# A change to a kernel

A Trainium2 kernel in Tile for eight cores. Each change is traced through the code before it is run; then its result is given, and at the end why.

## The inputs

From the reference program:

~~~python
D_MODEL = 2048
BATCH = 1
SEQ = 512
DEPTH = 1
N_META = 16
CHUNK = 64
META_PAD = CHUNK - N_META
MLSTM_HEADS = 8
QK_HEAD_DIM = D_MODEL // 16
V_HEAD_DIM = D_MODEL // 8
D_QK = MLSTM_HEADS * QK_HEAD_DIM
D_V = MLSTM_HEADS * V_HEAD_DIM
D_CONV = D_MODEL
CONV_WIDTH = 31
PEER_HEADS = 8
PEER_KEYS = 128
PEER_EXPERTS = PEER_KEYS * PEER_KEYS
PEER_TOPK = 16
PEER_QDIM = 256
PEER_HALF = PEER_QDIM // 2
PEER_BLOCK = 128
FORGET_BIAS = 3.0
LOG_ZERO_GATE = -1.0e4
EPS = 1e-6
SEG_SIZES = (D_QK, D_QK, D_V, D_V, MLSTM_HEADS, MLSTM_HEADS, MLSTM_HEADS, MLSTM_HEADS, 2 * D_CONV, 2 * D_MODEL)
SPLIT_POINTS = tuple(sum(SEG_SIZES[:i + 1]) for i in range(len(SEG_SIZES) - 1))
D_IN_TOTAL = sum(SEG_SIZES)
kernel_name = 'hybrid_mlstm_conformer_peer_encoder'
_drawn_inputs = setup_float32
def setup_float32(seed: int = 0) -> dict:
    key = jax.random.key(0)
    ks = jax.random.split(key, 20)
    def nrm(kk, shape, scale):
        return jax.random.normal(kk, shape, jnp.float32) * scale
    f_f0 = SPLIT_POINTS[4]
    f_b0 = SPLIT_POINTS[6]
    b_in = nrm(ks[4], (DEPTH, D_IN_TOTAL), 0.02)
    b_in = b_in.at[:, f_f0:f_f0 + MLSTM_HEADS].add(FORGET_BIAS).at[:, f_b0:f_b0 + MLSTM_HEADS].add(FORGET_BIAS)
    return {
        'x': nrm(ks[0], (BATCH, SEQ, D_MODEL), 1.0),
        'meta_tokens': nrm(ks[1], (N_META, D_MODEL), 1.0),
        'norm1_w': 1.0 + nrm(ks[2], (DEPTH, D_MODEL), 0.02),
        'w_in': nrm(ks[3], (DEPTH, D_MODEL, D_IN_TOTAL), D_MODEL ** -0.5),
        'b_in': b_in,
        'mlstm_norm_w': 1.0 + nrm(ks[5], (DEPTH, D_V), 0.02),
        'w_mlstm_out': nrm(ks[6], (DEPTH, D_V, D_MODEL), D_V ** -0.5),
        'conv_w': nrm(ks[7], (DEPTH, CONV_WIDTH, D_CONV), CONV_WIDTH ** -0.5),
        'conv_b': nrm(ks[8], (DEPTH, D_CONV), 0.02),
        'conv_ln_w': 1.0 + nrm(ks[9], (DEPTH, D_CONV), 0.02),
        'conv_ln_b': nrm(ks[10], (DEPTH, D_CONV), 0.02),
        'w_conv_out': nrm(ks[11], (DEPTH, D_CONV, D_MODEL), D_CONV ** -0.5),
        'b_conv_out': nrm(ks[12], (DEPTH, D_MODEL), 0.02),
        'w_o': nrm(ks[13], (DEPTH, D_MODEL, D_MODEL), D_MODEL ** -0.5),
        'norm2_w': 1.0 + nrm(ks[14], (DEPTH, D_MODEL), 0.02),
        'peer_w_q': nrm(ks[15], (DEPTH, D_MODEL, PEER_HEADS * PEER_QDIM), D_MODEL ** -0.5),
        'peer_sub_keys': nrm(ks[16], (DEPTH, 2, PEER_KEYS, PEER_HALF), PEER_HALF ** -0.5),
        'peer_u': nrm(ks[17], (DEPTH, PEER_EXPERTS, D_MODEL), D_MODEL ** -0.5),
        'peer_v': nrm(ks[18], (DEPTH, PEER_EXPERTS, D_MODEL), 0.5),
        'final_norm_w': 1.0 + nrm(ks[19], (D_MODEL,), 0.02),
    }
def setup_float32(seed=0):
    import zlib
    import numpy as np
    out = dict(_drawn_inputs(seed))
    spreads = {}
    factors = {}
    for name, (base, spread) in spreads.items():
        noise = np.random.default_rng([zlib.crc32(name.encode()), seed]).standard_normal(out[name].shape)
        drawn = base * np.exp(spread * noise) if base else spread * noise
        out[name] = jnp.asarray(drawn.astype(out[name].dtype))
    for name, factor in factors.items():
        out[name] = (out[name] * factor).astype(out[name].dtype)
    return out
def setup_inputs():
    return {k: jnp.asarray(v).astype(jnp.bfloat16) for k, v in setup_float32(0).items()}
~~~

## The kernel

This version passes the check below. Parts that the changes do not touch are left out, as marked.

~~~python
import concourse.bass as bass
from concourse import mybir
from concourse.kernels.custom_comms.mesh import tile_mesh_allgather_device, tile_mesh_alltoall_device
BF = mybir.dt.bfloat16
F32 = mybir.dt.float32
U16 = mybir.dt.uint16
A = mybir.AluOpType
AF = mybir.ActivationFunctionType
AX = mybir.AxisListType
ALL = ("core_a", "core_b", "hbm")
RG = [list(range(8))]
EPS = 1e-6
NM = 16
T = 512
TT = NM + T
D = 2048
KT = 16
OFF_Q, OFF_K, OFF_V, OFF_O, OFF_G4, OFF_A, OFF_GL, OFF_GA, OFF_GB = 0, 1024, 2048, 4096, 6144, 6176, 8224, 10272, 12320
def input_shard_spec():
    col = (None, None, ALL)
    vec = (None, ALL)
    return {
        "mlstm_norm_w": vec, "w_mlstm_out": col, "conv_w": col, "conv_b": vec, "conv_ln_w": vec,
        "conv_ln_b": vec, "w_conv_out": col, "b_conv_out": vec, "w_o": col, "norm2_w": vec,
        "x": (None, ALL, None), "peer_w_q": col, "peer_u": (None, ALL, None), "peer_v": (None, ALL, None),
    }
def kernel(tc, ins, outs):
    nc = tc.nc
    out = outs[0]
    pe, act, dve, pool, sp = nc.tensor, nc.scalar, nc.vector, nc.gpsimd, nc.sync
    pidS = sp.partition_id()
    pidV = dve.partition_id()
    P0 = tc.alloc_tile_pool(name="p0", bufs=1) if False else None
    import contextlib
    import itertools
    es = contextlib.ExitStack()
    P0 = es.enter_context(tc.sbuf_pool(name="p0", bufs=1))
    PS = es.enter_context(tc.psum_pool(name="ps", bufs=8))
    def bank(shape=(128, 512), dt=F32, name="bk"):
        return PS.tile(list(shape), dt, name=name, tag="bk")
    def sub(pool_, shape, dt, name, tag=None, bufs=None):
        kw = {}
        if tag:
            kw["tag"] = tag
        if bufs:
            kw["bufs"] = bufs
        return pool_.tile(list(shape), dt, name=name, **kw)
    ident = P0.tile([128, 128], BF, name="ident")
    identf = P0.tile([128, 128], F32, name="identf")
    onesb = P0.tile([128, 128], BF, name="onesb")
    onesf = P0.tile([128, 128], F32, name="onesf")
    selF = P0.tile([2, 128], F32, name="selF")
    selB = P0.tile([2, 128], F32, name="selB")
    epsc = P0.tile([128, 1], F32, name="epsc")
    mhalf = P0.tile([128, 1], F32, name="mhalf")
    cols = P0.tile([128, 26], F32, name="cols")
    cw = P0.tile([128, 2, 31], F32, name="cw")
    fwbc = P0.tile([128, 512], BF, name="fwbc")
    KTt = P0.tile([128, 2, 128], BF, name="KTt")
    ssum = P0.tile([128, 32], BF, name="ssum")
    qsel = P0.tile([128, 128], F32, name="qsel")
    sel24 = P0.tile([24, 128], BF, name="sel24")
    iotab = P0.tile([128, 128], BF, name="iotab")
    bif = P0.tile([2, 2], F32, name="bif")
    uv = [None] * 4
    ET = mybir.EngineType
    es_m = contextlib.ExitStack()
    es_m.enter_context(tc.manual_schedule(engines={ET.PE, ET.Activation, ET.DVE, ET.Pool, ET.SP}))
    bon2 = qsel
    bon3 = P0.tile([128, 128], F32, name="bon3")
    PW = es.enter_context(tc.sbuf_pool(name="puv", bufs=1, side="right"))
    def agbuf(name):
        return PA.tile([128, 8, 512], BF, name=name, tag="ag", bufs=3)
    def uvbuf(name, shape):
        return PW.tile(shape, BF, name=name, tag="uv", bufs=4)
    es1 = contextlib.ExitStack()
    P1 = es1.enter_context(tc.sbuf_pool(name="p1", bufs=1))
    xoR = P1.tile([128, 8, 2, 64], BF, name="xoR")
    xw = P1.tile([128, 2, 512], F32, name="xw")
    uTh = [P1.tile([128, 8, 2, 4, 64], BF, name=f"uT{g}") for g in range(2)]
    uM = P1.tile([128, KT, NM], BF, name="uM")
    gr = P1.tile([2, 8, 2, 64], F32, name="gr")
    def wbuf(name):
        return P1.tile([128, KT, 256], BF, name=name, tag="w", bufs=3)
    def proj(wt, c0, n=128, meta=False, gs=range(2), pm0=None):
        pm = pm0 or bank((128, 512))
        for g in (gs if len(gs) < 2 else (1, 0)):
            for k in range(8):
                kk = 8 * (k // 4) + 4 * g + k % 4
                pe.matmul(pm[0:n, :].rearrange("p (r t) -> p r t", t=64), lhsT=wt[:, kk, c0:c0 + n], rhs=uTh[g][:, :, k // 4, k % 4, :], start=(k == 0 and (g == 0 if len(gs) < 2 else g == 1)), stop=(k == 7 and (g == 1 if len(gs) < 2 else g == 0)), skip_group_check=True)
        return pm, (proj_meta(wt, c0, n) if meta else None)
    def proj_meta(wt, c0, n=128):
        pq = bank((128, NM))
        for k in range(KT):
            pe.matmul(pq[0:n, :], lhsT=wt[:, k, c0:c0 + n], rhs=uM[:, k, :], start=(k == 0), stop=(k == KT - 1))
        return pq
    w_in = ins["w_in"][0]
    def wslice(base, n):
        return w_in[:, bass.ds(pidS * n + base, n)].rearrange("(k p) n -> p k n", p=128)
    cq, ck, co, ca, cg, cga, cgb, ccb, clw, clb, cbo, cnw, cw2, cbv = 0, 1, 2, 4, 6, 8, 10, 12, 14, 16, 18, 20, 22, 24
    def col(c):
        return cols[:, c:c + 1]
    x = ins["x"][0]
    esE = contextlib.ExitStack()
    PE_ = esE.enter_context(tc.sbuf_pool(name="pe_", bufs=1, side="right", reuse_waits="tile"))
    with tc.sbuf_pool(name="px", bufs=1) as PX:
        bones = PX.tile([128, 128], F32, name="bones")
        xt = PX.tile([128, 1024], BF, name="xt")
        warm = PX.tile([128, 1], F32, name="warm")
        w1bc = PX.tile([128, 1024], BF, name="w1bc")
        mt = PX.tile([128, 256], BF, name="mt")
        wg32 = PX.tile([128, KT, 32], BF, name="wg32")
        rows = P1.tile([26, 128], BF, name="rows")
        big = P1.tile([2, 2], BF, name="big")
        cwr = P1.tile([31, 256], BF, name="cwr")
        skr = P1.tile([128, 2, 128], BF, name="skr")
        wgl = wbuf("wgl")
        wg = P1.tile([128, KT, 34], BF, name="wg")
        ssq = PX.tile([128, 6], F32, name="ssq")
        rst = PX.tile([128, 5], F32, name="rst")
        junk = PX.tile([128, 1024], BF, name="junk")
        xs = PX.tile([128, 1024], BF, name="xs")
        xm = PX.tile([128, 256], F32, name="xm")
        ux = PX.tile([128, KT, 64], BF, name="ux")
        uss = [PX.tile([128, 2, 4, 64], BF, name=f"us{g}") for g in range(2)]
        rowsN = PX.tile([16, 128], BF, name="rowsN")
        colsN = PX.tile([128, 16], F32, name="colsN")
        wgP = PX.tile([128, KT, 48], BF, name="wgP")
        gsb = PX.tile([16, 2, 64], F32, name="gsb")
        b_in = ins["b_in"]
        bb = b_in[0, OFF_A:OFF_A + 8192].rearrange("(s c) -> s c", c=2048)[:, bass.ds(pidS * 256, 256)]
        bg = b_in[0, OFF_G4:OFF_G4 + 32].rearrange("(d g h) -> d g h", d=2, g=2)
        for e in range(2):
            sp.dma_start(out=xt[64 * e:64 * e + 64, :], in_=x[:, 1024 * e:1024 * e + 1024])
        for e in range(2):
            sp.dma_start(out=w1bc[64 * e:64 * e + 64, :], in_=ins["norm1_w"][0:1, 1024 * e:1024 * e + 1024].broadcast_to([64, 1024]))
        sp.dma_start(out=wgl[:], in_=wslice(OFF_GL, 256))
        for s_ in range(4):
            sp.dma_start(out=rows[4 + 2 * s_:6 + 2 * s_, :], in_=bb[s_].rearrange("(a p) -> a p", p=128))
        sp.dma_start(out=rows[0:2, :], in_=b_in[0, OFF_Q:OFF_Q + 2048].rearrange("(s c) -> s c", c=1024)[:, bass.ds(pidS * 128, 128)])
        sp.dma_start(out=rows[2:4, :], in_=b_in[0, bass.ds(pidS * 256 + OFF_O, 256)].rearrange("(a p) -> a p", p=128))
        sp.dma_start(out=rows[24:26, :], in_=b_in[0, bass.ds(pidS * 256 + OFF_V, 256)].rearrange("(a p) -> a p", p=128))
        for g in range(2):
            sp.dma_start(out=big[:, g:g + 1], in_=bg[:, g, bass.ds(pidS, 1)])
        vecs = ("conv_b", "conv_ln_w", "conv_ln_b", "b_conv_out", "mlstm_norm_w", "norm2_w")
        for q_, nm in enumerate(vecs[3:]):
            sp.dma_start(out=rows[18 + 2 * q_:20 + 2 * q_, :], in_=ins[nm][0, :].rearrange("(a p) -> a p", p=128))
        sp.dma_start(out=cwr[:], in_=ins["conv_w"][0])
        sp.dma_start(out=skr[:], in_=ins["peer_sub_keys"][0].rearrange("h k d -> k h d"))
        dve.memset(mhalf[:], -0.5)
        dve.memset(onesf[:], 1.0)
        dve.memset(onesb[:], 1.0)
        dve.memset(epsc[:], EPS)
        dve.memset(wg[:], 0.0)
        dve.memset(wgP[:], 0.0)
        pool.affine_select(out=identf[:], in_=onesf[:], pattern=[[-1, 128]], base=0, channel_multiplier=1, compare_op=A.is_equal, fill=0.0)
        pool.affine_select(out=bon2[:], in_=onesf[:], pattern=[[-1, 128]], base=64, channel_multiplier=1, compare_op=A.is_equal, fill=0.0)
        pool.affine_select(out=bon3[:], in_=onesf[:], pattern=[[-1, 128]], base=-64, channel_multiplier=1, compare_op=A.is_equal, fill=0.0)
        pool.dma_start(out=mt[:], in_=ins["meta_tokens"][:, :].rearrange("t (e c) -> (t e) c", c=256))
        pool.dma_start(out=wg32[:], in_=w_in[:, OFF_G4:OFF_G4 + 32].rearrange("(k p) n -> p k n", p=128))
        dve.tensor_copy(out=ident[:], in_=identf[:])
        dve.tensor_tensor(out=bon2[:], in0=bon2[:], in1=bon3[:], op=A.add)
        dve.tensor_tensor(out=bon2[:], in0=bon2[:], in1=identf[:], op=A.add)
        pool.affine_select(out=bones[:].rearrange("p (t e) -> p t e", e=8), in_=onesf[:].rearrange("p (t e) -> p t e", e=8), pattern=[[-8, 16], [0, 8]], base=0, channel_multiplier=1, compare_op=A.is_ge, fill=0.0)
        pool.affine_select(out=bones[:].rearrange("p (t e) -> p t e", e=8), in_=bones[:].rearrange("p (t e) -> p t e", e=8), pattern=[[8, 16], [0, 8]], base=7, channel_multiplier=-1, compare_op=A.is_ge, fill=0.0)
        act.activation(out=warm[:], in_=mhalf[:], func=AF.Square)
        act.activation(out=junk[:], in_=xt[:], func=AF.Square, accum_out=ssq[:, 0:1])
        act.activation(out=junk[:, 0:256], in_=mt[:], func=AF.Square, accum_out=ssq[:, 4:5])
        act.dma_start(out=rowsN[:], in_=ins["norm1_w"][0, :].rearrange("(a p) -> a p", p=128))
        for q_, nm in enumerate(vecs[:3]):
            act.dma_start(out=rows[12 + 2 * q_:14 + 2 * q_, :], in_=ins[nm][0, :].rearrange("(a p) -> a p", p=128))
        for c_, bo in ((0, bon2), (4, bones)):
            mp = bank((128, 2))
            pe.matmul(mp[:, 0:1], lhsT=bo[:], rhs=ssq[:, c_:c_ + 1], start=True, stop=True)
            dve.tensor_scalar(out=ssq[:, c_ + 1:c_ + 2], in0=mp[:, 0:1], scalar1=1.0 / D, scalar2=EPS, op0=A.mult, op1=A.add)
            pool.tensor_tensor(out=rst[:, c_:c_ + 1], in0=ssq[:, c_ + 1:c_ + 2], in1=mhalf[:], op=A.pow)
        for g in range(2):
            h = slice(512 * g, 512 * g + 512)
            dve.scalar_tensor_tensor(out=xs[:, h], in0=xt[:, h], scalar=rst[:, 0:1], in1=w1bc[:, h], op0=A.mult, op1=A.mult)
        wgv = wg32[:].rearrange("p k (d g h) -> p k d g h", d=2, g=2)
        for g in range(2):
            pool.tensor_copy(out=wgP[:, :, 32 * g:32 * g + 16].rearrange("p k (h d) -> p k d h", d=2), in_=wgv[:, :, :, g, :])
        for g in range(2):
            pt = bank((128, 4, 128), BF)
            for kk in range(4):
                k = 4 * g + kk
                pe.transpose(out=pt[:, kk, :], in_=xs[:, 128 * k:128 * k + 128], identity=ident[:])
            for e in range(2):
                (act.copy if e == 0 else dve.tensor_copy)(out=uss[g][:, e], in_=pt[:, :, 64 * e:64 * e + 64])
        gps = bank((48, 64))
        for kk in range(KT):
            pe.matmul(gps[:], lhsT=wgP[:, kk, :], rhs=uss[kk // 4 % 2][:, kk // 8, kk % 4, :], start=(kk == 0), stop=(kk == KT - 1))
        for g in range(2):
            act.copy(out=gsb[:, g, :], in_=gps[32 * g:32 * g + 16, :])
        with tc.collective(replica_groups=RG, shared_outs=[uTh[0][:], uTh[1][:], gr[:]], sems=3) as cc_:
            inc = {}
            inc[0] = cc_.remote_dma_broadcast_einops(uTh[0][:], uss[0][:], remote_sem=cc_.sems[0], repeat="R p e k t -> S p R e k t")
            inc[2] = cc_.remote_dma_broadcast_einops(gr[:], gsb[:], remote_sem=cc_.sems[2], rearrange="R (S d) g t -> S d R g t")
            inc[1] = cc_.remote_dma_broadcast_einops(uTh[1][:], uss[1][:], remote_sem=cc_.sems[1], repeat="R p e k t -> S p R e k t")
            for g, dst in ((0, uTh[0]), (2, gr), (1, uTh[1])):
                cc_.wait_inc(cc_.sems[g], inc[g], acquire=[dst[:]])
        dve.tensor_scalar(out=xm[:], in0=mt[:], scalar1=rst[:, 4:5], scalar2=None, op0=A.mult)
        dve.tensor_copy(out=wg[:, :, 0:2], in_=wgv[:, :, :, 0, bass.ds(pidV, 1)].rearrange("p k d o -> p k (d o)"))
        dve.tensor_copy(out=wg[:, :, 32:34], in_=wgv[:, :, :, 1, bass.ds(pidV, 1)].rearrange("p k d o -> p k (d o)"))
        for g in range(2):
            pt = bank((128, 4, 128), BF)
            for kk in range(4):
                k = 4 * g + kk
                pe.transpose(out=pt[:, kk, :], in_=xt[:, 128 * k:128 * k + 128], identity=ident[:])
            (act.copy if g == 0 else dve.tensor_copy)(
                out=ux[:].rearrange("p (e k) t -> p e k t", e=2)[:, :, 4 * g:4 * g + 4, :],
                in_=pt[:].rearrange("p k (e t) -> p e k t", e=2),
            )
        ptm = bank((128, 2, 128))
        for h in range(2):
            pe.transpose(out=ptm[:, h, :], in_=xm[:, 128 * h:128 * h + 128], identity=identf[:])
        pt = bank((128, 16), BF)
        pe.transpose(out=pt[:], in_=rowsN[:], identity=ident[0:16, 0:16])
        dve.tensor_copy(out=colsN[:], in_=pt[:])
        dve.tensor_tensor(
            out=uM[:].rearrange("p (e h) t -> p e h t", h=2),
            in0=ptm[:].rearrange("p h (t e) -> p e h t", e=8),
            in1=colsN[:].rearrange("p (e h) -> p e h", h=2).unsqueeze(3).broadcast_to([128, 8, 2, NM]),
            op=A.mult,
        )
        act.activation(out=warm[:], in_=mhalf[:], func=AF.Softplus)
        pq = proj_meta(wg, 0, 34)
        pw = bank()
        for _ in range(5):
            pe.matmul(pw[:].rearrange("p (a b) -> p a b", a=4), lhsT=onesb[:], rhs=onesb[:].unsqueeze(1).broadcast_to([128, 4, 128]), start=True, stop=True)
        wa = wbuf("wa")
        wqk = wbuf("wqk")
        for w_ in (wa, wqk):
            pool.tensor_copy(out=w_[0:1, 0, 0:256], in_=uss[1][0:1, 0, :, :].rearrange("p a b -> p (a b)"))
        sp.dma_start(out=wa[:], in_=wslice(OFF_A, 256))
        sp.dma_start(out=wqk[:, :, 0:128], in_=wslice(OFF_Q, 128))
        sp.dma_start(out=wqk[:, :, 128:256], in_=wslice(OFF_K, 128))
        tile_mesh_alltoall_device(tc, xoR[:], ux[:], "R p (S a) t -> S p R a t", replica_groups=RG)
        dve.tensor_scalar(out=selF[:], in0=onesf[0:2, :], scalar1=-1.0, scalar2=None, op0=A.mult)
        pool.affine_select(out=selB[:], in_=selF[:], pattern=[[0, 128]], base=-1, channel_multiplier=1, compare_op=A.is_equal, fill=0.0)
        pool.affine_select(out=selF[:], in_=selF[:], pattern=[[0, 128]], base=0, channel_multiplier=1, compare_op=A.is_equal, fill=0.0)
        dve.tensor_copy(out=bif[:], in_=big[:])
        dve.tensor_scalar(out=bif[:, 1:2], in0=bif[:, 1:2], scalar1=-1.0, scalar2=None, op0=A.mult)
        def row(name):
            return PE_.tile([2, TT], F32, name=name, tag="row", bufs=6)
        Ir = row("Ir")
        nl = row("nl")
        act.activation(out=nl[:, 0:NM], in_=pq[32:34, :], func=AF.Softplus, scale=-1.0, bias=bif[:, 1:2])
        act.activation(out=nl[:, NM:TT].rearrange("p (r t) -> p r t", t=64), in_=gr[:, :, 1, :], func=AF.Softplus, scale=-1.0, bias=bif[:, 1:2])
        act.activation(out=Ir[:, 0:NM], in_=pq[0:2, :], func=AF.Identity, bias=bif[:, 0:1])
        act.activation(out=Ir[:, NM:TT].rearrange("p (r t) -> p r t", t=64), in_=gr[:, :, 0, :], func=AF.Identity, bias=bif[:, 0:1])
        RA = PE_.tile([128, TT], F32, name="RA")
        dve.memset(RA[:], 0.0)
        def scans(rev):
            d0 = 32 if rev else 0
            def v(t):
                return t[:, ::-1] if rev else t[:]
            Fc = row("Fc")
            dve.tensor_tensor_scan(out=v(Fc), data0=onesf[0:2, 0:1].broadcast_to([2, TT]), data1=v(nl), initial=0.0, op0=A.mult, op1=A.subtract)
            ar = RA[d0:d0 + 2, :]
            dve.tensor_tensor(out=ar, in0=Ir[:], in1=Fc[:], op=A.subtract)
            Mr = row("Mr")
            av = ar[:, ::-1] if rev else ar
            dve.tensor_tensor_scan(out=v(Mr), data0=av, data1=av, initial=0.0, op0=A.max, op1=A.max)
            dve.tensor_tensor(out=RA[64 + d0:66 + d0, :], in0=Fc[:], in1=Mr[:], op=A.add)
            return Mr
        sc_f = scans(False)
        lpm = [proj(wgl, 128 * a, 128, gs=[0])[0] for a in range(2)]
        pt = bank((128, 26), BF)
        pe.transpose(out=pt[:], in_=rows[:], identity=ident[0:26, 0:26])
        dve.tensor_copy(out=cols[:], in_=pt[:])
        pt = bank((128, 2, 32), BF)
        for a in range(2):
            pe.transpose(out=pt[:, a, 0:31], in_=cwr[:, 128 * a:128 * a + 128], identity=ident[0:31, 0:31])
        dve.tensor_copy(out=cw[:], in_=pt[:, :, 0:31])
    PM = es1.enter_context(tc.sbuf_pool(name="pm", bufs=1, reuse_waits="tile"))
    def f2k(name):
        return PM.tile([128, 512], F32, name=name, tag="f2k", bufs=6)
    def b1k(name, bufs=5):
        return PM.tile([128, 512], BF, name=name, tag="b1k", bufs=bufs)
    def load_u(j):
        uv[j] = uvbuf(f"ut{j}", [128, KT, 512])
        sp.dma_start_transpose(out=uv[j][:], in_=ins["peer_u"][0, 512 * j:512 * j + 512, :])
    load_u(0)
    wv = wbuf("wv")
    sp.dma_start(out=wv[:], in_=wslice(OFF_V, 256))
    load_u(1)
    wo_ = wbuf("wo_")
    sp.dma_start(out=wo_[:], in_=wslice(OFF_O, 256))
    load_u(2)
    load_u(3)
    wgb = wbuf("wgb")
    sp.dma_start(out=wgb[:], in_=wslice(OFF_GB, 256))
    NPE, NPO, NP0 = 5, 14, 5
    dgs = []
    for k in range(NPE):
        dg = PE_.tile([128, 128], BF, name="dg", tag="dg", bufs=NPE)
        pool.tensor_scalar(out=dg[:], in0=ident[:], scalar1=cw[:, 1, k:k + 1], scalar2=None, op0=A.mult)
        dgs.append(dg)
    c2 = [PM.tile([128, 512], F32, name=f"cc{a}") for a in range(2)]
    cps, sgs = [], []
    for a in range(2):
        cp = PE_.tile([128, TT + 30], BF, name="cp", tag="cp", bufs=2)
        dve.memset(cp[:, 0:15], 0.0)
        dve.memset(cp[:, 15 + TT:30 + TT], 0.0)
        cps.append(cp)
    def conv_gate(a):
        gm, gq = proj(wgl, 128 * a, 128, True, [1], lpm[a])
        sg = PE_.tile([128, TT], F32, name="sg", tag="sg", bufs=2)
        act.activation(out=sg[:, 0:NM], in_=gq[:], func=AF.Sigmoid, bias=col(cg + a))
        act.activation(out=sg[:, NM:TT], in_=gm[:], func=AF.Sigmoid, bias=col(cg + a))
        sgs.append(sg)
    def conv_in(a):
        am, aq = proj(wa, 128 * a, 128, True)
        cp = cps[a]
        return lambda: (
            dve.scalar_tensor_tensor(out=cp[:, 15:15 + NM], in0=aq[:], scalar=col(ca + a), in1=sgs[a][:, 0:NM], op0=A.add, op1=A.mult),
            dve.scalar_tensor_tensor(out=cp[:, 15 + NM:15 + TT], in0=am[:], scalar=col(ca + a), in1=sgs[a][:, NM:TT], op0=A.add, op1=A.mult),
        )
    conv_gate(0)
    sc_b = scans(True)
    ci0 = conv_in(0)
# ... lines 323 to 328 left out
    def pool_taps(a, ks):
        for k in ks:
            first = k == (0 if a == 0 else NPE)
            tp = c2[a] if first else f2k("tp")
            x_ = cps[a][:, NM + k:NM + k + 512]
            if first:
                act.activation(out=tp[:], in_=x_, func=AF.Identity, scale=cw[:, a, k:k + 1], bias=col(ccb + a))
            else:
                act.activation(out=tp[:], in_=x_, func=AF.Copy, scale=cw[:, a, k:k + 1])
                pool.tensor_tensor(out=c2[a][:], in0=c2[a][:], in1=tp[:], op=A.add)
    cB = f2k("cB")
    cB1 = f2k("cB1")
    def tap(a, k, ac, first=False):
        x_ = cps[a][:, NM + k:NM + k + 512]
        if first:
            dve.tensor_scalar(out=ac[:], in0=x_, scalar1=cw[:, a, k:k + 1], scalar2=None, op0=A.mult)
        else:
            dve.scalar_tensor_tensor(out=ac[:], in0=x_, scalar=cw[:, a, k:k + 1], in1=ac[:], op0=A.mult, op1=A.add)
    pool_taps(0, range(NP0))
    act.copy(out=KTt[:], in_=pkt[:])
    K1 = NPE + NPO
    for k in range(NP0, NP0 + 6):
        tap(0, k, cB, k == NP0)
    ci1()
    t1 = list(range(K1, 31))
    for n, k in enumerate(range(NP0 + 6, 31)):
        if t1:
            tap(1, t1[0], cB1, t1[0] == K1)
            t1.pop(0)
            tap(0, k, cB)
        else:
            tap(0, k, c2[0] if n % 2 else cB)
    assert not t1
    acol = P1.tile([128, 10], F32, name="acol")
    nb = {}
    emc = P1.tile([128, 8], F32, name="emc")
    LS = -0.5 * 4.852030263919617
    def gate_row(d, sel, Mr):
        pb = bank()
        pe.matmul(pb[:], lhsT=sel[:], rhs=Mr[:, NM:TT], start=True, stop=True)
        nbt = PE_.tile([128, 512], F32, name=f"nb{d}")
        act.copy(out=nbt[:], in_=pb[:])
        nb[d] = nbt
    qT = P1.tile([128, 512], BF, name="qT")
# ... lines 373 to 388 left out
    kTt = P1.tile([128, TT], BF, name="kTt")
# ... lines 390 to 398 left out
    def score(j):
        n, c0 = (128, NM + 128 * j) if j < 4 else (NM, 0)
        sps = bank()
        pe.matmul(sps[0:n, :], lhsT=kTt[:, c0:c0 + n], rhs=qT[:], start=True, stop=True)
        spsd[j] = sps
    def decay(j):
        n = 128 if j < 4 else NM
        sps = spsd[j]
        lo = 128 * j if j < 4 else 0
        df = f2k("df")
        act.activation(out=df[0:n, lo:512], in_=nb["f"][0:n, lo:512], func=AF.Exp, bias=acol[0:n, j:j + 1])
        if j < 4:
            pool.affine_select(out=df[:, lo:lo + 128], in_=df[:, lo:lo + 128], pattern=[[1, 128]], base=0, channel_multiplier=-1, compare_op=A.is_ge, fill=0.0)
        pf = PE_.tile([128, 512], BF, name="pf", tag="pf", bufs=5)
        dve.tensor_tensor(out=pf[0:n, lo:512], in0=sps[0:n, lo:512], in1=df[0:n, lo:512], op=A.mult)
        Pf[j] = pf
        if j < 4:
# ... lines 416 to 419 left out
            pb_ = PE_.tile([128, 512], BF, name="pb_", tag="pb", bufs=4)
            dve.tensor_tensor(out=pb_[:, 0:hi], in0=sps[:, 0:hi], in1=db[:, 0:hi], op=A.mult)
            Pb[j] = pb_
    Vs = P1.tile([128, 5, 256], BF, name="Vs")
    vts = []
    def v_evac(v, vm, vq):
        vT = b1k("vT")
        act.activation(out=vT[:], in_=vm[:], func=AF.Identity, bias=col(cbv + v))
        vTm = P1.tile([128, NM], BF, name=f"vTm{v}")
        act.activation(out=vTm[:], in_=vq[:], func=AF.Identity, bias=col(cbv + v))
        vts.append((vT, vTm))
    def v_tr(v):
        vT, vTm = vts[v]
        pt = bank((128, 5, 128), BF)
        for j in range(4):
            pe.transpose(out=pt[:, j, :], in_=vT[:, 128 * j:128 * j + 128], identity=ident[:])
        pe.transpose(out=pt[0:NM, 4, :], in_=vTm[:], identity=ident[:])
        act.copy(out=Vs[:, 0:4, 128 * v:128 * v + 128], in_=pt[:, 0:4, :])
        act.copy(out=Vs[0:NM, 4, 128 * v:128 * v + 128], in_=pt[0:NM, 4, :])
    for j in (4, 0, 1, 2, 3):
        score(j)
# ... lines 441 to 458 left out
    def bcast_cols(ct_, n):
        hl = P1.tile([128, 2, 8], BF, name="hl", tag="hl", bufs=2)
        dve.tensor_copy(out=hl[:, 0, 0:n], in_=ct_[:, 0:n])
        dve.tensor_tensor(out=hl[:, 1, 0:n], in0=ct_[:, 0:n], in1=hl[:, 0, 0:n], op=A.subtract)
        def run():
            res_ = []
            for di in range(n // 4):
                rb_ = bank((128, 4, 128))
                for i in range(4):
                    for h in range(2):
                        pe.matmul(rb_[:, i, :], lhsT=hl[:, h, 4 * di + i:4 * di + i + 1].broadcast_to([128, 128]), rhs=ident[:], start=(h == 0), stop=(h == 1), skip_group_check=True)
                res_.append(rb_[:].rearrange("p a b -> p (a b)"))
            return res_
        return run
    dcp = bank((128, 8))
    for di, Pd in ((0, Pf), (1, Pb)):
        for i in range(4):
            js = [4] + list(range(i + 1)) if di == 0 else list(range(i, 4))
            for idx, j in enumerate(js):
                n = 128 if j < 4 else NM
                pe.matmul(dcp[:, 4 * di + i:4 * di + i + 1], lhsT=Pd[j][0:n, 128 * i:128 * i + 128], rhs=onesb[0:n, 0:1], start=(idx == 0), stop=(idx == len(js) - 1), skip_group_check=True)
    statp = bank((128, 8))
    for s_ in range(2):
        for i in range(4):
            for a in range(2):
                pe.matmul(statp[:, 4 * s_ + i:4 * s_ + i + 1], lhsT=cvs[a][s_][:, 128 * i:128 * i + 128], rhs=onesb[:, 0:1], start=(a == 0), stop=(a == 1), skip_group_check=True)
    v_tr(1)
    dnc = P1.tile([128, 8], F32, name="dnc")
# ... lines 487 to 489 left out
    stat = P1.tile([128, 8], F32, name="stat")
    act.copy(out=stat[:], in_=statp[:])
    stall = P1.tile([128, 8, 8], F32, name="stall")
    tile_mesh_allgather_device(tc, stall[:], stat[:], "R p s -> S p R s", replica_groups=RG)
    wga = wbuf("wga")
    pool.tensor_copy(out=wga[0:1, 0, 0:8], in_=stall[0:1, 0, :])
    sp.dma_start(out=wga[:], in_=wslice(OFF_GA, 256))
    dn_run = bcast_cols(dnc, 8)
    nums = {}
    for d, order, Pd in (("f", (4, 0, 1, 2, 3), Pf), ("b", (3, 2, 1, 0), Pb)):
        for v in range(2):
            nm_ = bank()
            for idx, j in enumerate(order):
                n = 128 if j < 4 else NM
                lo, hi = (0, 512)
                if d == "f" and j < 4:
# ... lines 506 to 510 left out
        if d == "f":
            dns = {}
            for d_, rb_ in zip("fb", dn_run()):
                dn = f2k("dn")
                act.copy(out=dn[:], in_=rb_)
                dns[d_] = dn
    om0, _ = proj(wo_, 0)
    lnc = P1.tile([128, 8], F32, name="lnc")
    lnr = P1.tile([128, 8], F32, name="lnr")
# ... lines 520 to 526 left out
    for v in range(2):
        hs_ = PM.tile([128, 512], F32, name=f"hsum{v}")
# ... lines 529 to 544 left out
    PA = es.enter_context(tc.sbuf_pool(name="pag", bufs=1, side="right", reuse_waits="tile"))
    uAll = PA.tile([128, KT, 512], BF, name="uAll")
    cAll_ = [agbuf(f"cAll{a}") for a in range(2)]
    wcv = PA.tile([128, KT, 256], BF, name="wcv", tag="ag", bufs=3)
    sp.dma_start(out=wcv[:], in_=ins["w_conv_out"][0].rearrange("(k p) n -> p k n", p=128))
    sos = [PM.tile([128, 512], F32, name=f"so{v}", tag="so", bufs=2) for v in range(2)]
    act.activation(out=sos[0][:], in_=om0[:], func=AF.Sigmoid, bias=col(co))
# ... lines 552 to 558 left out
    def y_in(a, part):
        y, sy = ys[a]
        if part == 0:
            dve.tensor_tensor(out=y[:], in0=c2[a][:], in1=lnR, op=A.mult)
            dve.tensor_tensor(out=y[:], in0=y[:], in1=lnM, op=A.add)
        else:
            dve.tensor_scalar(out=y[:], in0=y[:], scalar1=col(clw + a), scalar2=col(clb + a), op0=A.mult, op1=A.add)
            act.activation(out=sy[:], in_=y[:], func=AF.Sigmoid)
    rsc = P1.tile([128, 4], F32, name="rsc")
# ... lines 568 to 573 left out
    def c_out(a):
        sc = b1k("sc")
        dve.tensor_tensor(out=sc[:], in0=ys[a][0][:], in1=ys[a][1][:], op=A.mult)
        g_ = cAll_[a]
        tile_mesh_allgather_device(tc, g_[:], sc[:], "R p t -> S p R t", replica_groups=RG)
        cAll.append(g_)
    def h_out(v):
        h_ = f2k("hn_")
        dve.scalar_tensor_tensor(out=h_[:], in0=hsum[v][:], scalar=col(cnw + v), in1=rsh, op0=A.mult, op1=A.mult)
        ho = b1k("ho")
        dve.tensor_tensor(out=ho[:], in0=h_[:], in1=sos[v][:], op=A.mult)
        g_ = uAll[:, 8 * v:8 * v + 8, :]
        tile_mesh_allgather_device(tc, g_, ho[:], "R p t -> S p R t", replica_groups=RG)
        hAll.append(g_)
    sgb = [PM.tile([128, 2, 512], F32, name="sgb")]
    sga = [PM.tile([128, 2, 512], F32, name="sga")]
    def gate_proj(s_, wt, cc0, v):
        gm, _ = proj(wt, 128 * v)
        act.activation(out=s_[:, v, :], in_=gm[:], func=AF.Sigmoid, bias=col(cc0 + v))
    c_out(0)
    y_in(1, 1)
# ... lines 595 to 603 left out
    pool.tensor_copy(out=wml[0:1, 0, 0:256], in_=hAll[1][0:1, 0, 0:256])
    sp.dma_start(out=wml[:], in_=ins["w_mlstm_out"][0].rearrange("(k p) n -> p k n", p=128))
    for c in range(2):
        pool.tensor_scalar(out=xw[:, c, :].rearrange("p (r t) -> p r t", t=64), in0=xoR[:, :, c, :], scalar1=col(cw2 + c), scalar2=None, op0=A.mult)
    gate_proj(sga[0], wga, cga, 0)
    gate_proj(sga[0], wga, cga, 1)
    def load_w(nm):
        w = wbuf("w_" + nm)
        sp.dma_start(out=w[:], in_=ins[nm][0].rearrange("(k p) n -> p k n", p=128))
        return w
    wout = load_w("w_o")
    wpq = load_w("peer_w_q")
    def gather2(th, src, fill):
        t_ = TH[th]
        uv_ = uAll[:, :, t_].rearrange("p (r a) t -> p r a t", a=2)
        with tc.collective(replica_groups=RG, shared_outs=[uAll[:, :, t_]], sems=2) as cc_:
            inc = []
            for m in range(2):
                fill(m)
                inc.append(cc_.remote_dma_broadcast_einops(uv_[:, :, m, :], src[:, m, 0:t_.stop - t_.start], remote_sem=cc_.sems[m], repeat="R p t -> S p R t"))
            for m in range(2):
                cc_.wait_inc(cc_.sems[m], inc[m], acquire=[uv_[:, :, m, :]])
    TH = (slice(0, 320), slice(320, 512))
    TR = (slice(0, 5), slice(5, 8))
    def gmm(w, rhs, n):
        res_ = []
        for m in range(2):
            ps_ = bank()
            for k in range(16):
                a, r_ = k // 8, k % 8
                pe.matmul(ps_[:, 0:n], lhsT=w[:, 2 * r_ + a, 128 * m:128 * m + 128], rhs=rhs(a, r_), start=(k == 0), stop=(k == 15), skip_group_check=True)
            res_.append(ps_)
        return res_
    for th in range(2):
# ... lines 638 to 646 left out
        mg = PM.tile([128, 2, 320], BF, name="mg", tag="so", bufs=2)
        def fill_m(m):
            t2 = f2k("t2")
            dve.tensor_tensor(out=t2[:, 0:n], in0=ya[m][:, 0:n], in1=sga[0][:, m, t_], op=A.mult)
            dve.tensor_tensor(out=mg[:, m, 0:n], in0=t2[:, 0:n], in1=t1s[m][:, 0:n], op=A.add)
        gather2(th, mg, fill_m)
    h1 = PM.tile([128, 2, 512], BF, name="h1")
    sqs = [b1k(f"sq1{m}") for m in range(2)]
    for th in range(2):
# ... lines 656 to 658 left out
        hw = PM.tile([128, 2, 320], BF, name="hw", tag="so", bufs=2)
        gather2(th, hw, lambda m: dve.scalar_tensor_tensor(out=hw[:, m, 0:n], in0=hp[m][:, 0:n], scalar=col(cw2 + m), in1=xw[:, m, t_], op0=A.mult, op1=A.add))
        for m in range(2):
            h1f = f2k("h1f")
            dve.tensor_tensor(out=h1f[:, 0:n].rearrange("p (r t) -> p r t", t=64), in0=hp[m][:, 0:n].rearrange("p (r t) -> p r t", t=64), in1=xoR[:, TR[th], m, :], op=A.add)
            act.activation(out=sqs[m][:, t_], in_=h1f[:, 0:n], func=AF.Square)
            act.copy(out=h1[:, m, t_], in_=h1f[:, 0:n])
    late = agbuf("late")
    h1tok = late[:, 6:8, :].rearrange("p a (b c) -> p (a b) c", c=256)
    sqc = late[:, 4, 0:8].bitcast(F32)
    sq8 = late[:, 4, 64:128].bitcast(F32).rearrange("p (r s) -> p r s", s=4)
    for th in range(2):
# ... lines 671 to 673 left out
        if th == 0:
            rcp = bank((128, 4))
            for i in range(4):
                for m in range(2):
                    pe.matmul(rcp[:, i:i + 1], lhsT=sqs[m][:, 128 * i:128 * i + 128], rhs=onesb[:, 0:1], start=(m == 0), stop=(m == 1), skip_group_check=True)
            act.copy(out=sqc, in_=rcp[:])
            tile_mesh_allgather_device(tc, sq8, sqc, "R p s -> S p R s", replica_groups=RG)
        for m in range(2):
            act.copy(out=late[:, m, t_], in_=ps_[m][:, 0:n])
            dve.tensor_tensor(out=late[:, 2 + m, t_], in0=ps_[m][:, 0:n], in1=late[:, m, t_], op=A.subtract)
    qp = [(late[:, m, :], late[:, 2 + m, :]) for m in range(2)]
    for i in range(4):
        pt = bank((128, 2, 128), BF)
        for m in range(2):
            pe.transpose(out=pt[:, m, :], in_=h1[:, m, 128 * i:128 * i + 128], identity=ident[:])
        act.copy(out=h1tok[:, i, :], in_=pt[:].rearrange("p a b -> p (a b)"))
    es_m.close()
    es1.close()
    es2 = contextlib.ExitStack()
    P2 = es2.enter_context(tc.sbuf_pool(name="p2", bufs=1, reuse_waits="tile"))
    gz = P2.tile([128, 16, 512], BF, name="gz")
    PR = es2.enter_context(tc.sbuf_pool(name="pr", bufs=1, reuse_waits="tile"))
    scr = PA.tile([128, 32, 128], BF, name="scr", tag="ag", bufs=3)
    scrf = scr[:].rearrange("p a b -> p (a b)").bitcast(F32)
    RR = scrf[0:48, 512:1024]
    rcol = PR.tile([128, 4], F32, name="rcol")
    rhl = PR.tile([128, 2, 4], BF, name="rhl")
    rbc = PR.tile([128, 512], F32, name="rbc")
# ... lines 702 to 704 left out
    for q in range(4):
        sp.dma_start(out=fwbc[32 * q:32 * q + 32, :], in_=ins["final_norm_w"][512 * q:512 * q + 512].unsqueeze(0).broadcast_to([32, 512]))
    pool.affine_select(out=sel24[:], in_=onesb[0:24, :], pattern=[[3, 8], [0, 16]], base=2, channel_multiplier=-1, compare_op=A.is_ge, fill=0.0)
    pool.affine_select(out=sel24[:], in_=sel24[:], pattern=[[-3, 8], [0, 16]], base=0, channel_multiplier=1, compare_op=A.is_ge, fill=0.0)
    pool.iota(iotab[:], [[1, 128]], base=0, channel_multiplier=0, allow_small_or_imprecise_dtypes=True)
    spt = PA.tile([128, 8, 512], BF, name="spt", tag="ag", bufs=3)
    sp3 = spt[:, 0:3, :]
    S0r = PR.tile([24, 16, 512], BF, name="S0r")
    RJ = PR.tile([128, 3, 512], F32, name="RJ")
    Jp = PR.tile([128, 512, 2], BF, name="Jp")
    e1b = PR.tile([128, 512], BF, name="e1b")
    routed = []
    for i in range(4):
# ... lines 718 to 724 left out
        def rt(shape, name, dt=F32, bufs=2):
            return PR.tile(shape, dt, name=name, tag=name, bufs=bufs)
# ... lines 727 to 769 left out
    def pay_t(i):
        pay, s0 = routed[i]
        pt = bank()
        pe.transpose(out=pt[:, 0:128], in_=s0[:], identity=identf[:])
        pe.transpose(out=pt[0:48, 128:256], in_=pay[:], identity=identf[:])
        c0 = slice(128 * i, 128 * i + 128)
        act.copy(out=RR[:, c0], in_=pt[0:48, 128:256])
        res = PR.tile([128, 128], F32, name="res", tag="res", bufs=1)
        act.copy(out=sp3[:, 0, c0], in_=pt[:, 0:128])
        dve.tensor_tensor(out=res[:], in0=pt[:, 0:128], in1=sp3[:, 0, c0], op=A.subtract)
        pool.tensor_copy(out=sp3[:, 1, c0], in_=res[:])
        pool.tensor_tensor(out=sp3[:, 2, c0], in0=res[:], in1=sp3[:, 1, c0], op=A.subtract)
    def exchange():
        with tc.collective(replica_groups=RG, shared_outs=[RJ[:]], sems=1) as cc_:
            tot = 0
            for f in range(3):
                tot += cc_.remote_dma_broadcast_einops(RJ[:, f, :], RR[16 * f:16 * f + 16, :], remote_sem=cc_.sems[0], repeat="R b t -> S (R b) t")
            cc_.wait_inc(cc_.sems[0], tot, acquire=[RJ[:]])
        tile_mesh_alltoall_device(tc, S0r[:], sp3, "R (S i) f t -> S (R f) i t", replica_groups=RG)
        dve.tensor_copy(out=Jp[:], in_=RJ[:, 0, :].unsqueeze(2).broadcast_to([128, 512, 2]))
        act.copy(out=e1b[:], in_=RJ[:, 2, :])
    def rstd_rows():
        bcp = bank((128, 4, 128))
        for i in range(4):
            for h in range(2):
                pe.matmul(bcp[:, i, :], lhsT=rhl[:, h, i:i + 1].broadcast_to([128, 128]), rhs=ident[:], start=(h == 0), stop=(h == 1), skip_group_check=True)
        act.copy(out=rbc[:], in_=bcp[:].rearrange("p a b -> p (a b)"))
    vv_ = []
    def load_v(j, eng):
        t_ = uvbuf(f"vv{j}", [128, 4, D])
        if j == 0:
            pool.tensor_copy(out=t_[0:1, 0, 0:512], in_=S0r[0:1, 0, :])
        eng.dma_start(out=t_[:], in_=ins["peer_v"][0, 512 * j:512 * j + 512, :].rearrange("(i p) n -> p i n", p=128))
        vv_.append(t_)
    Aws, Gts = {}, {}
    def gate_a(i, gs=range(4)):
        c0 = slice(128 * i, 128 * i + 128)
        if i not in Aws:
            Aws[i] = PR.tile([128, 16, 128], BF, name="Aw", tag="Aw", bufs=2)
            Gts[i] = PR.tile([128, 16, 128], BF, name="Gt", tag="Gt", bufs=2)
        Aw = Aws[i]
        for g in gs:
            sp_i = bank((128, 4, 128))
            pe.matmul(sp_i[:], lhsT=sel24[:], rhs=S0r[:, 4 * g:4 * g + 4, c0], start=True, stop=True)
            mk = PR.tile([128, 4, 128], BF, name="mk", tag="mk", bufs=4)
            dve.tensor_tensor(out=mk[:], in0=sp_i[:], in1=RJ[:, 1, c0].unsqueeze(1).broadcast_to([128, 4, 128]), op=A.is_ge)
            e0 = PR.tile([128, 4, 128], BF, name="e0", tag="e0", bufs=4)
# ... lines 817 to 819 left out
    def gate_g(i, c):
        t0 = 128 * i + 32 * c
        Bt = PA.tile([128, 32, 128], BF, name="Bt", tag="ag", bufs=3)
# ... lines 823 to 829 left out
        for t in range(32):
            pe.matmul(gp[:, t, :], lhsT=Bt[:, t, :], rhs=Aws[i][:, :, 32 * c + t], start=True, stop=True, skip_group_check=True)
        act.copy(out=Gts[i][:, :, 32 * c:32 * c + 32], in_=gp[:].rearrange("p t i -> p i t"))
    def gate_act(i, cs=range(4), e0_=0, e1_=16):
        c0 = slice(128 * i + 32 * cs[0], 128 * i + 32 * cs[-1] + 32)
        dve.tensor_tensor(out=gz[:, e0_:e1_, c0], in0=gz[:, e0_:e1_, c0], in1=Gts[i][:, e0_:e1_, 32 * cs[0]:32 * cs[-1] + 32], op=A.mult)
    def z_block(i):
        zp = bank()
        u_ = uv[i // 4]
        for k in range(KT):
            pe.matmul(zp[:], lhsT=u_[:, k, 128 * (i % 4):128 * (i % 4) + 128], rhs=uAll[:, k, :], start=(k == 0), stop=(k == KT - 1))
        zps[i] = zp
    def z_act(i):
        zs = PR.tile([128, 512], BF, name="zs", tag="zs", bufs=2)
        dve.tensor_tensor(out=zs[:], in0=zps[i][:], in1=rbc[:], op=A.mult)
        act.activation(out=gz[:, i, :], in_=zs[:], func=AF.Gelu_apprx_tanh)
    zps = {}
    s16 = PR.tile([128, 16], F32, name="s16")
    q32 = PR.tile([128, 32], F32, name="q32")
    hooks = {
        1: lambda: pay_t(0), 2: lambda: pay_t(1), 3: lambda: pay_t(2),
        4: lambda: (pay_t(3), exchange(), load_v(0, sp)),
        7: lambda: (gate_a(0), load_v(1, sp)), 8: lambda: gate_a(1),
        9: lambda: gate_g(0, 0), 10: lambda: gate_g(0, 1),
        11: lambda: (load_v(2, sp), gate_g(0, 2)), 12: lambda: gate_g(0, 3),
        13: lambda: (gate_a(2), gate_g(1, 0)), 14: lambda: (gate_act(0, range(4), 0, 12), gate_g(1, 1), gate_g(1, 2)),
        15: lambda: (gate_act(0, range(4), 12, 16), load_v(3, sp), gate_g(1, 3)),
    }
    for i in range(16):
# ... lines 859 to 870 left out
    def evac(pc_, q, ob):
        if q % 2:
            act.copy(out=pc_[:, 512 * q:512 * q + 512], in_=ob[:])
        else:
            dve.tensor_copy(out=pc_[:, 512 * q:512 * q + 512], in_=ob[:])
    def vmm(ob, i, q, e):
        pe.matmul(ob[:], lhsT=gz[:, e, 128 * i:128 * i + 128], rhs=vv_[e // 4][:, e % 4, 512 * q:512 * q + 512], start=(e == 0), stop=(e == 15), skip_group_check=True)
    def send(i, pc_):
        own = pc_[:, bass.ds(pidV * 256, 256)]
        dve.tensor_tensor(out=own, in0=own, in1=h1tok[:, i, :], op=A.add)
        rc = P3.tile([128, D], BF, name="rc", tag="rc", bufs=1)
        tile_mesh_alltoall_device(tc, rc[:], pc_[:], "R (S t) n -> S (R t) n", replica_groups=RG)
        fin[i] = rc
    fin = {}
    def final1(i):
        rc = fin[i]
        fp = bank()
        for q in range(4):
            pe.matmul(fp[32 * q:32 * q + 32, :], lhsT=ssum[:], rhs=rc[:, 512 * q:512 * q + 512], start=True, stop=True, skip_group_check=True)
        yo = P3.tile([128, 512], BF, name="yo", tag="yo", bufs=2)
        sv_ = P3.tile([128, 2], F32, name="sv_", tag="sv_", bufs=2)
        act.activation(out=yo[:], in_=fp[:], func=AF.Square, accum_out=sv_[:, 0:1])
        fin[i] = (fp, sv_, yo)
    def final2(i):
# ... lines 895 to 898 left out
        rs_ = P3.tile([128, 1], F32, name="rs_", tag="rs_", bufs=2)
        pool.tensor_tensor(out=rs_[:], in0=sv_[:, 1:2], in1=mhalf[:], op=A.pow)
        dve.scalar_tensor_tensor(out=yo[:], in0=fp[:], scalar=rs_[:, 0:1], in1=fwbc[:], op0=A.mult, op1=A.mult)
        fo = P3.tile([128, D], BF, name="fo", tag="fo", bufs=1)
        parts = ((0, 1, 2, 3),) if i < 3 else ((0, 1), (2, 3))
        with tc.collective(replica_groups=RG, shared_outs=[fo[:]], sems=len(parts)) as cc_:
            tots = []
# ... lines 906 to 912 left out
        for qs in parts:
            sp.dma_start(out=out[0, 128 * i:128 * i + 128, 512 * qs[0]:512 * qs[-1] + 512], in_=fo[:, 512 * qs[0]:512 * qs[-1] + 512])
    def send_q(q, pc_, rc):
        tile_mesh_alltoall_device(tc, rc[:, 512 * q:512 * q + 512], pc_[:, 512 * q:512 * q + 512], "R (S t) n -> S (R t) n", replica_groups=RG)
    for i in range(4):
        if i == 3:
            hpad = P3.tile([128, D], BF, name="hpad", tag="pc_", bufs=2)
            pool.memset(hpad[:], 0.0)
            dve.tensor_copy(out=hpad[:, bass.ds(pidV * 256, 256)], in_=h1tok[:, 3, :])
            rc3 = P3.tile([128, D], BF, name="rc", tag="rc", bufs=1)
        pc_ = P3.tile([128, D], BF, name="pc_", tag="pc_", bufs=2)
        if i == 0:
            obs = [bank() for _ in range(4)]
            for e0_, e1_ in ((0, 12), (12, 16)):
                for q in range(4):
                    for e in range(e0_, e1_):
                        vmm(obs[q], i, q, e)
                    if e1_ == 16:
                        evac(pc_, q, obs[q])
                    else:
                        if q == 0:
                            gate_act(1)
# ... lines 935 to 937 left out
            gate_act(2)
        else:
            for q in range(4):
                ob = bank()
# ... lines 942 to 947 left out
                if i == 3:
                    dve.tensor_tensor(out=pc_[:, 512 * q:512 * q + 512], in0=ob[:], in1=hpad[:, 512 * q:512 * q + 512], op=A.add)
                    send_q(q, pc_, rc3)
                else:
                    evac(pc_, q, ob)
                if i == 1:
# ... lines 954 to 963 left out
~~~

## The check

Each version is built for the chip and then run in the instruction-level simulator with its race detector on. The run must end, and the outputs must be finite and agree with the reference within bounds. A version can fail by a data race, a semaphore race, a deadlock, NaN or inf, wrong values, a read of memory that it has not written, or a refusal by the build. The simulator fills memory that was never written with NaN and refuses most reads of bytes that still belong to an earlier tile. Tile gives a tile its slot at its first write; tiles of one tag take their slots in the order in which the code first writes them, while other ready work may be reordered; a deadlock over slots is found when the kernel is built.

## Change 1, to the kernel above

~~~diff
--- before.py
+++ after.py
@@ -99,6 +99,7 @@
         return w_in[:, bass.ds(pidS * n + base, n)].rearrange("(k p) n -> p k n", p=128)
     cq, ck, co, ca, cg, cga, cgb, ccb, clw, clb, cbo, cnw, cw2, cbv = 0, 1, 2, 4, 6, 8, 10, 12, 14, 16, 18, 20, 22, 24
     def col(c):
+        c = 4 + (c - 4) // 2 + 4 * (c % 2) if 4 <= c < 12 else c
         return cols[:, c:c + 1]
     x = ins["x"][0]
     esE = contextlib.ExitStack()
@@ -134,18 +135,17 @@
             sp.dma_start(out=xt[64 * e:64 * e + 64, :], in_=x[:, 1024 * e:1024 * e + 1024])
         for e in range(2):
             sp.dma_start(out=w1bc[64 * e:64 * e + 64, :], in_=ins["norm1_w"][0:1, 1024 * e:1024 * e + 1024].broadcast_to([64, 1024]))
+        for a in range(2):
+            sp.dma_start(out=rows[4 + 4 * a:8 + 4 * a, :], in_=bb[:, 128 * a:128 * a + 128])
+        sp.dma_start(out=big[:], in_=bg[:, :, bass.ds(pidS, 1)].rearrange("d g h -> d (g h)"))
         sp.dma_start(out=wgl[:], in_=wslice(OFF_GL, 256))
-        for s_ in range(4):
-            sp.dma_start(out=rows[4 + 2 * s_:6 + 2 * s_, :], in_=bb[s_].rearrange("(a p) -> a p", p=128))
         sp.dma_start(out=rows[0:2, :], in_=b_in[0, OFF_Q:OFF_Q + 2048].rearrange("(s c) -> s c", c=1024)[:, bass.ds(pidS * 128, 128)])
         sp.dma_start(out=rows[2:4, :], in_=b_in[0, bass.ds(pidS * 256 + OFF_O, 256)].rearrange("(a p) -> a p", p=128))
         sp.dma_start(out=rows[24:26, :], in_=b_in[0, bass.ds(pidS * 256 + OFF_V, 256)].rearrange("(a p) -> a p", p=128))
-        for g in range(2):
-            sp.dma_start(out=big[:, g:g + 1], in_=bg[:, g, bass.ds(pidS, 1)])
+        sp.dma_start(out=cwr[:], in_=ins["conv_w"][0])
         vecs = ("conv_b", "conv_ln_w", "conv_ln_b", "b_conv_out", "mlstm_norm_w", "norm2_w")
         for q_, nm in enumerate(vecs[3:]):
             sp.dma_start(out=rows[18 + 2 * q_:20 + 2 * q_, :], in_=ins[nm][0, :].rearrange("(a p) -> a p", p=128))
-        sp.dma_start(out=cwr[:], in_=ins["conv_w"][0])
         sp.dma_start(out=skr[:], in_=ins["peer_sub_keys"][0].rearrange("h k d -> k h d"))
         dve.memset(mhalf[:], -0.5)
         dve.memset(onesf[:], 1.0)
@@ -166,20 +166,21 @@
         act.activation(out=warm[:], in_=mhalf[:], func=AF.Square)
         act.activation(out=junk[:], in_=xt[:], func=AF.Square, accum_out=ssq[:, 0:1])
         act.activation(out=junk[:, 0:256], in_=mt[:], func=AF.Square, accum_out=ssq[:, 4:5])
-        act.dma_start(out=rowsN[:], in_=ins["norm1_w"][0, :].rearrange("(a p) -> a p", p=128))
-        for q_, nm in enumerate(vecs[:3]):
-            act.dma_start(out=rows[12 + 2 * q_:14 + 2 * q_, :], in_=ins[nm][0, :].rearrange("(a p) -> a p", p=128))
+        pool.dma_start(out=rowsN[:], in_=ins["norm1_w"][0, :].rearrange("(a p) -> a p", p=128))
+        pool.dma_start(out=rows[12:14, :], in_=ins[vecs[0]][0, :].rearrange("(a p) -> a p", p=128))
         for c_, bo in ((0, bon2), (4, bones)):
             mp = bank((128, 2))
             pe.matmul(mp[:, 0:1], lhsT=bo[:], rhs=ssq[:, c_:c_ + 1], start=True, stop=True)
             dve.tensor_scalar(out=ssq[:, c_ + 1:c_ + 2], in0=mp[:, 0:1], scalar1=1.0 / D, scalar2=EPS, op0=A.mult, op1=A.add)
             pool.tensor_tensor(out=rst[:, c_:c_ + 1], in0=ssq[:, c_ + 1:c_ + 2], in1=mhalf[:], op=A.pow)
+        for q_ in (1, 2):
+            pool.dma_start(out=rows[12 + 2 * q_:14 + 2 * q_, :], in_=ins[vecs[q_]][0, :].rearrange("(a p) -> a p", p=128))
+        wgv = wg32[:].rearrange("p k (d g h) -> p k d g h", d=2, g=2)
+        for g in range(2):
+            act.copy(out=wgP[:, :, 32 * g:32 * g + 16].rearrange("p k (h d) -> p k d h", d=2), in_=wgv[:, :, :, g, :])
         for g in range(2):
             h = slice(512 * g, 512 * g + 512)
             dve.scalar_tensor_tensor(out=xs[:, h], in0=xt[:, h], scalar=rst[:, 0:1], in1=w1bc[:, h], op0=A.mult, op1=A.mult)
-        wgv = wg32[:].rearrange("p k (d g h) -> p k d g h", d=2, g=2)
-        for g in range(2):
-            pool.tensor_copy(out=wgP[:, :, 32 * g:32 * g + 16].rearrange("p k (h d) -> p k d h", d=2), in_=wgv[:, :, :, g, :])
         for g in range(2):
             pt = bank((128, 4, 128), BF)
             for kk in range(4):
~~~

### Trace

1. The hunks in order.
   - Hunk 1: `col(c)` remaps 4..11 to `4 + (c - 4) // 2 + 4 * (c % 2)`, so it reads different columns of `cols`.
   - Hunk 2, on the SP queue: four bias DMAs into `rows[4:12]` become two, moved ahead of `wgl`. Two DMAs into `big` become one. `cwr` moves ahead of the `vecs[3:]` loads.
   - Hunk 3: the loads of `rowsN` and `rows[12:18]` move from the ACT queue to the Pool queue, with rows 14..17 placed after the two `pow` instructions. The two `wgP` fills move from Pool to ACT and come before the `xs` multiplies. `wgv` is defined earlier.
   - No PSUM bank, tag, tile shape or collective semaphore changes.

2. Layout of `rows[4:12]`. `bb` has shape [4, 256]: segments A, GL, GA, GB at stride 2048, 256 columns from `pidS * 256`. Before, row 4+2s+a held segment s, half a. Now `rows[4 + 4 * a:8 + 4 * a, :]` takes `bb[:, 128 * a:128 * a + 128]`, shape [4, 128], so row 4+4a+s holds it. For a=0 these are rows 4..7, for a=1 rows 8..11. Together the rows 4..11 are covered once, with no gap.

3. Does `col` agree with that layout? With c = 4+2s+a, `(c - 4) // 2` is s and `c % 2` is a, so the result is 4+s+4a.
   - `ca` = 4, 5 gives 4, 8 (A).
   - `cg` = 6, 7 gives 5, 9 (GL).
   - `cga` = 8, 9 gives 6, 10 (GA).
   - `cgb` = 10, 11 gives 7, 11 (GB).

   Each is the row written for that segment and half. `co + v` is 2, 3 and `ccb + a` is 12, 13, both outside the remap. `cols` is filled whole by one transpose of `rows[:]` and one copy, so column number equals row number. Printed readers of `cols` all call `col(...)`. The left-out parts may hold further readers, which cannot be checked here.

4. Is each of the 26 rows still written before `pe.transpose(out=pt[:], in_=rows[:], ...)`? Rows 0:2, 2:4 and 24:26 are unchanged, 4:12 come from the new pair, 12:14 from the Pool load of `vecs[0]`, 14:16 and 16:18 from the loop over q_ in (1, 2), and 18:24 from `vecs[3:]`. All 26 are written, ahead of the transpose in program order. `vecs` is assigned in the SP section above the Pool loads. The conv names land as before: `conv_b` in 12, 13, `conv_ln_w` in 14, 15, `conv_ln_b` in 16, 17. Writers on two queues touch disjoint partitions, and the dependency of the transpose on each DMA comes from Tile's access history.

5. `big`. `bg` has steps d 16, g 8, h 1. `bg[:, :, bass.ds(pidS, 1)]` is [2, 2, 1], and `"d g h -> d (g h)"` yields [2, 2] with steps 16 and 8. Can a dim of step 8 merge with a dim of one element? The unchanged `wgv[:, :, :, 0, bass.ds(pidV, 1)].rearrange("p k d o -> p k (d o)")` forms the same kind of merge with a dynamic slice of one. Values: `big[d, 0]` is g=0, `big[d, 1]` is g=1, as the two old column loads gave, and `bif[:, 0:1]`, `bif[:, 1:2]` read them so.

6. Is the source of step 8 in the last dim a legal DMA? The Trainium skill's DMA page says a non-contiguous last dim lowers to one descriptor per element. Four elements of 2 bytes make four descriptors. The destination steps partitions in dim 0 only, and no element is named twice.

7. The Pool DMAs. `rowsN` and `rows` are bf16 tiles, and the simulator inputs are bf16, so no cast arises; a plain load may be issued from GpSimd anyway. Removing the ACT issue removes no wait that another reader relies on: `rowsN` is read by `pe.transpose(out=pt[:], in_=rowsN[:], ...)`, which follows the DMA in program order and is tracked through the tile.

8. The `wgP` fill on ACT. Output: `wgP[:, :, 32 * g:32 * g + 16]` viewed as p k d h, with steps k 48, d 1, h 2. Input: `wgv[:, :, :, g, :]`, with steps k 32, d 16, h 1. That is the partition dim and three free dims of 16, 2, 8 on both sides, matching the four-dim operand form. Both sides are bf16 in SBUF, which ScalarE may read and write. g=0 writes columns 0..15, g=1 columns 32..47; columns 16..31 stay zero from `dve.memset(wgP[:], 0.0)`, which precedes in program order, so the write-after-write across DVE and ACT is tracked. Copy is in every table set, by the Trainium skill's ScalarE page.

9. Who writes `wg32` first? `pool.dma_start(out=wg32[:], ...)` stands well above, so the RAW is seen when ACT's copy is traced. The name `wgv` is assigned before both the copies and the later DVE copies into `wg`. `gps` matmuls read `wgP` after both copies.

10. Does moving work among queues make a cycle? ACT in order: `warm`, square of `xt`, square of `mt`, two `wgP` copies, the `uss` copies (e == 0), `gsb`. The `wgP` copies need the `wg32` DMA and the memset. Pool in order: three affine selects (need `onesf`), DMAs of `mt` and `wg32`, two selects for `bones`, `rowsN`, rows 12:14, `pow` 0, `pow` 4, rows 14:18. `wg32` is issued before any Pool wait on ACT. `pow` 4 needs DVE, which needs the PE product, which needs ACT's third activation, which needs `mt`, issued already. The ACT copies stand behind that activation, so nothing in the chain waits on them. DVE's `xs` needs `rst` from Pool; its `uss` copies need PE. No edge runs back, so every wait ends.

11. SP order. The moved loads wait for no compute: their targets `rows`, `big`, `cwr` and `wgl` are first uses of single-purpose tiles, or the first of tag "w" with 3 slots. `wgl` stays ahead of `wa` and `wqk`, so that tag's order is kept. No tile grows, so no space sum moves.

12. PSUM: `mp` twice, `pt` twice, `gps` keep their order of banks; `wgP` and the new copies touch no PSUM.

13. Weighing. The riskiest access is the permuted bias read through `cols`. It is closed by `c = 4 + (c - 4) // 2 + 4 * (c % 2)`, which matches `rows[4 + 4 * a:8 + 4 * a, :]` for all eight rows. The remaining doubt lies in left-out lines that might index `cols` directly, and in the builder's handling of the small strided `big` load. No fault was found; a pass is forecast.

Verdict before the run: it passes the check (chance of passing: 90 in 100).

### Result

The version passed the check.

## Why change 1 passed

A near version read memory that it had not written, or went out of bounds:

~~~text
concourse.bass_interp.WorkerFailure: Worker process crashed during simulation: 1 (exit code 1), 2 (exit code 1), 3 (exit code 1), 4 (exit code 1), 5 (exit code 1), 6 (exit code 1), 7 (exit code 1), 8 (exit code 1)
Worker 1 raised ValueError: rows_148: access pattern [[256, 4], [1, 256]] at element offset 512, with 2-byte elements, spans bytes [0, 512) of each partition, counted from the tensor's first byte there, but the tensor's bytes there are [0, 256). On trn2 a run past the end does not wrap into the next partition: it lands on whatever is allocated after the tensor in the same one. Keep the access inside the tensor, or allocate one tensor that covers the whole range
[cut]
~~~

From that version to this one:

~~~diff
--- before.py
+++ after.py
@@ -100,4 +100,5 @@
     cq, ck, co, ca, cg, cga, cgb, ccb, clw, clb, cbo, cnw, cw2, cbv = 0, 1, 2, 4, 6, 8, 10, 12, 14, 16, 18, 20, 22, 24
     def col(c):
+        c = 4 + (c - 4) // 2 + 4 * (c % 2) if 4 <= c < 12 else c
         return cols[:, c:c + 1]
     x = ins["x"][0]
@@ -135,5 +136,6 @@
         for e in range(2):
             sp.dma_start(out=w1bc[64 * e:64 * e + 64, :], in_=ins["norm1_w"][0:1, 1024 * e:1024 * e + 1024].broadcast_to([64, 1024]))
-        sp.dma_start(out=rows[4:12, :].rearrange("(s a) p -> s a p", a=2), in_=bb.rearrange("s (a p) -> s a p", p=128))
+        for a in range(2):
+            sp.dma_start(out=rows[4 + 4 * a:8 + 4 * a, :], in_=bb[:, 128 * a:128 * a + 128])
         sp.dma_start(out=big[:], in_=bg[:, :, bass.ds(pidS, 1)].rearrange("d g h -> d (g h)"))
         sp.dma_start(out=wgl[:], in_=wslice(OFF_GL, 256))
~~~

The place that could most easily have broken is the load of the four bias segments into `rows[4:12]`. The near version used one DMA with destination `rows[4:12, :].rearrange("(s a) p -> s a p", a=2)`. That view steps two rows in its leading dim and one whole row in its second dim. The message shows the result: `[[256, 4], [1, 256]]` at element offset 512 spans bytes [0, 512) of each partition, while the tensor holds [0, 256). The a=1 half would land after `rows` in the same partition.

The rule is in the message and on the Trainium skill's DMA page: the partition comes from dim 0 only, and later steps run inside that partition.

This version writes `rows[4 + 4 * a:8 + 4 * a, :]`, a [4, 128] block whose only partition step is dim 0, at 256 bytes per partition. The price is a new row order, 4+4a+s instead of 4+2s+a. The line `c = 4 + (c - 4) // 2 + 4 * (c % 2) if 4 <= c < 12 else c` maps every use of `col` to it: 4..11 become 4, 8, 5, 9, 6, 10, 7, 11, each the segment and half that its name means.

On a chip. No chip run of this version is shown, and a pass in the simulator leaves that open.

The trace in hindsight. Steps 2 and 3 decided it: the rows are covered once and the column map agrees for all eight. Step 6 stated that the destination "steps partitions in dim 0 only" for `big`. For `rows` the same rule, which felled the near version, was not spelled out, though step 2 gave the shape [4, 128]. Steps 3 and 13 left open whether unprinted lines index `cols` directly, and step 13 how the builder takes the strided `big` load. The pass shows that the build and the simulator take that load. For the unprinted lines it shows only that the outputs stay within the bounds.

To carry over. When small DMAs into a row-packed SBUF tile are merged, check that the SBUF side steps partitions in its leading dim alone. If the row order changes to allow that, recompute the column index for every reader of the transposed tile.
